# A change to a kernel

A Trainium2 kernel in Tile. Each change is traced through the code before it is run; then its result is given, and at the end why.

## The inputs

From the reference program:

~~~python
D_MODEL = 1024
BATCH = 1
SEQ = 512
DEPTH = 2
CHUNK = 64
N_A_LAYERS = DEPTH // 2
N_B_LAYERS = DEPTH - N_A_LAYERS
EPS = 1e-6
MA_HEADS = 8
MA_QK = 64
MA_V = D_MODEL // MA_HEADS
MA_CONV = 4
MA_QK_COLS = 2 * MA_HEADS * MA_QK
MA_PROJ = MA_QK_COLS + 2 * D_MODEL + 2 * MA_HEADS
SB_HEADS = 16
SB_DIM = D_MODEL // SB_HEADS
SB_BLOCK = 128
PEER_HEADS = 8
PEER_NKEYS = 128
PEER_EXPERTS = PEER_NKEYS * PEER_NKEYS
PEER_QDIM = 256
PEER_TOPK = 16
PEER_BLOCK = 128
kernel_name = 'hybrid_mlstm_stickbreaking_peer'
_drawn_inputs = setup_inputs
def setup_inputs(seed: int = 0) -> dict:
    key = jax.random.key(seed)
    ks = jax.random.split(key, 24)
    f32 = jnp.float32
    d = D_MODEL
    def nrm(k, shape, scale):
        return jax.random.normal(k, shape, f32) * scale
    def gain(k, shape):
        return 1.0 + 0.02 * jax.random.normal(k, shape, f32)
    if_base = jnp.concatenate([jnp.zeros((MA_HEADS,), f32), jnp.linspace(3.0, 6.0, MA_HEADS, dtype=f32)])
    return {
        'x': nrm(ks[0], (BATCH, SEQ, d), 1.0),
        'c': nrm(ks[1], (BATCH, d), 1.0),
        'ada_w': nrm(ks[2], (DEPTH, d, 6 * d), 0.5 * d ** -0.5),
        'ada_b': nrm(ks[3], (DEPTH, 6 * d), 0.01),
        'norm_mix_g': gain(ks[4], (DEPTH, d)),
        'norm_ffn_g': gain(ks[5], (DEPTH, d)),
        'ma_w_in': nrm(ks[6], (N_A_LAYERS, d, MA_PROJ), d ** -0.5),
        'ma_conv_w': nrm(ks[7], (N_A_LAYERS, MA_CONV, MA_QK_COLS), MA_CONV ** -0.5),
        'ma_b_if': if_base + nrm(ks[8], (N_A_LAYERS, 2 * MA_HEADS), 0.1),
        'ma_hnorm_g': gain(ks[9], (N_A_LAYERS, MA_HEADS, MA_V)),
        'ma_w_out': nrm(ks[10], (N_A_LAYERS, d, d), d ** -0.5),
        'kv_ada_w': nrm(ks[11], (d, 2 * d), 0.5 * d ** -0.5),
        'kv_ada_b': nrm(ks[12], (2 * d,), 0.01),
        'kv_norm_g': gain(ks[13], (d,)),
        'kv_w': nrm(ks[14], (d, 2 * d), d ** -0.5),
        'k_norm_g': gain(ks[15], (SB_DIM,)),
        'sb_w_q': nrm(ks[16], (N_B_LAYERS, d, d), d ** -0.5),
        'sb_q_norm_g': gain(ks[17], (N_B_LAYERS, SB_DIM)),
        'sb_w_out': nrm(ks[18], (N_B_LAYERS, d, d), d ** -0.5),
        'peer_w_q': nrm(ks[19], (DEPTH, d, PEER_HEADS * PEER_QDIM), d ** -0.5),
        'peer_sub_keys': nrm(ks[20], (DEPTH, 2, PEER_NKEYS, PEER_QDIM // 2), (PEER_QDIM // 2) ** -0.5),
        'peer_u': nrm(ks[21], (DEPTH, PEER_EXPERTS, d), d ** -0.5),
        'peer_v': nrm(ks[22], (DEPTH, PEER_EXPERTS, d), PEER_HEADS ** -0.5),
    }
def setup_inputs(seed=0):
    import zlib
    import numpy as np
    out = dict(_drawn_inputs(seed))
    spreads = {}
    factors = {'ada_b': 3.67,
     'norm_mix_g': 7.136,
     'norm_ffn_g': 4.581,
     'ma_hnorm_g': 8.0,
     'kv_ada_b': 8.0,
     'kv_norm_g': 8.0,
     'k_norm_g': 8.0,
     'sb_q_norm_g': 8.0}
    for name, (base, spread) in spreads.items():
        noise = np.random.default_rng([zlib.crc32(name.encode()), seed]).standard_normal(out[name].shape)
        drawn = base * np.exp(spread * noise) if base else spread * noise
        out[name] = __import__('jax').numpy.asarray(drawn.astype(out[name].dtype))
    for name, factor in factors.items():
        out[name] = (out[name] * factor).astype(out[name].dtype)
    return out
~~~

## The kernel

This version passes the check below. Parts that the changes do not touch are left out, as marked.

~~~python
from contextlib import ExitStack
import concourse.bass as bass
import concourse.tile as tile
from concourse import mybir
from concourse.masks import make_identity
F32 = mybir.dt.float32
F32R = mybir.dt.float32r
F16 = mybir.dt.float16
I32 = mybir.dt.int32
U32 = mybir.dt.uint32
AF = mybir.ActivationFunctionType
OP = mybir.AluOpType
AX = mybir.AxisListType
PSUM = bass.MemoryType.PSUM
DRAM = bass.MemoryType.DRAM
D = 1024
T = 512
KD = D // 128
EPS = 1e-6
NA = 128
LAYERS = 2
NGT = 1
ND = T - 128 * NGT
T0 = T - ND
NSUB = ND // 32
KPRE = 56
UROUTE = 230
UCHUNK = 22
RCHUNK = 2.2
KSB = 12
GSTEP = (6, 5, 4, 3, 2)
HLB = 4
CHUNK = 8
ROWS8 = ((0, 0), (0, 8), (1, 0), (2, 0))
NB4 = 13
NCAND = 8 * len(ROWS8) + 4 * NB4
GSCALE = 16384.0
MAGIC = 12582912.0
NEG = -3.0e38
TAP = None
def body(tc, nc, A, ctx):
    V, S, G, PE = nc.vector, nc.scalar, nc.gpsimd, nc.tensor
    const = ctx.enter_context(tc.tile_pool(name="const", bufs=1))
    xp = ctx.enter_context(tc.tile_pool(name="xp", bufs=1))
    wp = ctx.enter_context(tc.tile_pool(name="wp", bufs=3))
    dram = ctx.enter_context(tc.tile_pool(name="dram", bufs=1, space=DRAM))
    psA = ctx.enter_context(tc.tile_pool(name="psA", bufs=2, space=PSUM))
    def pp():
        return psA.tile([128, 512], F32, name="pp")
    cc = const.tile([128, KD], F32, name="cc")
    nc.sync.dma_start(cc, A["c"])
    csil = const.tile([128, KD], F32, name="csil")
    S.activation(csil, cc, AF.Silu)
    adab = const.tile([128, 14, KD], F32, name="adab")
    nc.sync.dma_start(adab[:, 0:12], A["ada_b"])
    nc.sync.dma_start(adab[:, 12:14], A["kv_ada_b"])
    mod = const.tile([128, 14, KD], F32, name="mod")
    gn = const.tile([128, 5, KD], F32, name="gn")
    nc.sync.dma_start(gn, A["gains"])
    geff = const.tile([128, 5, KD], F32, name="geff")
    ones = const.tile([128, 128], F32, name="ones")
    V.memset(ones, 1.0)
    eps = const.tile([128, 1], F32, name="eps")
    V.memset(eps, EPS)
    rt = const.tile([128, 4], F32, name="rt")
    scrap = const.tile([128, 1], F32, name="scrap")
    ident = const.tile([128, 128], F32, name="ident")
    make_identity(nc, ident)
    x = [xp.tile([128, T], F32, name=f"x{k}") for k in range(KD)]
    def hpair(pool):
        return [[pool.tile([128, T], F32R, name=f"h{a}{k}", bufs=1) for k in range(KD)] for a in "hl"]
    background = []
    def tick(n):
        for _ in range(min(n, len(background))):
            background.pop(0)()
    def split(hi, lo, src, eng):
        S.copy(hi, src)
        eng.tensor_tensor(lo, src, hi.bitcast(F32), op=OP.subtract)
    def wload(ap, eng):
        raw = wp.tile([128, 1024], F32, name="wraw")
        nc.sync.dma_start(raw, ap)
        hi = wp.tile([128, 1024], F32R, name="whi", bufs=HLB)
        lo = wp.tile([128, 1024], F32R, name="wlo", bufs=HLB)
        split(hi, lo, raw, eng)
        return hi, lo
    def proj(ps, w, h, t0=0):
        (hi, lo), (hh, hl) = w, h
        n = 0
        for k in range(KD):
            ws = slice(k * 128, (k + 1) * 128)
            for a, b in ((hi, hh), (hi, hl), (lo, hh)):
                PE.matmul(ps, a[:, ws], b[k][:, t0:T], start=n == 0, stop=n == 3 * KD - 1)
                n += 1
    def proj_v(ap, vt, pool, h, ticks=0):
        hh, hl = h
        for half in range(2):
            pv = [pool.tile([128, 512], F32, name=f"pv{t}", bufs=1) for t in range(4)]
            for kk in range(4):
                hi, lo = wload(ap[half, kk], G)
                tick(ticks)
                for k2 in range(2):
                    k = 2 * kk + k2
                    ws = slice(k2 * 512, (k2 + 1) * 512)
                    for t in range(4):
                        ts = slice(t * 128, (t + 1) * 128)
                        for i, (a, b) in enumerate(((hh, hi), (hh, lo), (hl, hi))):
                            PE.matmul(pv[t], a[k][:, ts], b[:, ws], start=k == 0 and i == 0, stop=k == KD - 1 and i == 2)
            for t in range(4):
                S.copy(vt[t][:, half * 512:(half + 1) * 512], pv[t])
    def ada(j, ap, pool, ring=None, flush=False):
        def start():
            acc[j] = pool.tile([128, 1024], F32, name="acc", bufs=2)
        def part(k):
            raw = ring[k % len(ring)] if ring else pool.tile([128, 1024], F32, name="araw", bufs=2)
            nc.sync.dma_start(raw, ap[k])
            if k == 0:
                V.tensor_scalar(acc[j], raw, csil[:, 0:1], None, op0=OP.mult)
            else:
                V.scalar_tensor_tensor(acc[j], raw, csil[:, k:k + 1], acc[j], op0=OP.mult, op1=OP.add)
        def end():
            ps = pp()
            for k in range(KD):
                PE.matmul(ps[:, k:k + 1], acc[j][:, k * 128:(k + 1) * 128], ones[:, 0:1], start=True, stop=True)
            V.tensor_tensor(mod[:, j], ps[:, 0:KD], adab[:, j], op=OP.add)
            if j in scale_of:
                gain(scale_of[j], j)
        def step(k):
            def run():
                if k == 0:
                    start()
                part(k)
                if k == KD - 1:
                    ends.append(end)
                if ends and (k == 3 or k == KD - 1 and flush):
                    ends.pop(0)()
            return run
        return [step(k) for k in range(KD)]
    acc, sums, ends = {}, {}, []
    scale_of = {1: 0, 4: 1, 7: 2, 10: 3, 13: 4}
    def gain(i, j):
        V.scalar_tensor_tensor(geff[:, i], mod[:, j], 1.0, gn[:, i], op0=OP.add, op1=OP.mult)
    def square(ss, k, pool, eng=None):
        if k == 0 and eng:
            sums[0] = pool.tile([128, T], F32, name="sqs", bufs=1)
            S.activation(sums[0], x[k], AF.Square)
            return
        sq = pool.tile([128, T], F32, name="sq", bufs=2)
        S.activation(sq, x[k], AF.Square)
        if eng and k < KD - 2:
            eng.tensor_tensor(sums[0], sums[0], sq, op=OP.add)
            return
        for a in ([sums[0]] if eng and k == KD - 2 else []) + [sq]:
            for t in range(4):
                PE.matmul(ss[:, t:t + 1], a[:, t * 128:(t + 1) * 128], ones[:, 0:1],
                          start=t == 0 and a is (sums[0] if eng else sq) and k == (KD - 2 if eng else 0),
                          stop=k == KD - 1 and t == 3)
    def sqrt_ahead():
        S.activation(scrap, eps, AF.Sqrt)
    def rstd(ss, pin=False):
        S.activation(rt, ss[:, 0:4], AF.Sqrt, bias=eps, scale=1.0 / D)
        r = V.reciprocal(rt, rt)
        if pin:
            tc.keep_in_program_order(r)
    def across(pool):
        pr = pp()
        for t in range(4):
            PE.matmul(pr[:, t * 128:(t + 1) * 128], rt[:, t:t + 1].to_broadcast([128, 128]), ident, start=True, stop=True)
        rr = pool.tile([128, T], F32, name="rr", bufs=1)
        V.tensor_copy(rr, pr)
        return rr
    def in_order():
        return tc.manual_schedule(engines={nc.vector.engine, nc.scalar.engine, nc.gpsimd.engine})
    def scaled(i, k, xa):
        S.activation(xa[k], x[k], AF.Copy, scale=geff[:, i, k:k + 1])
    def modulate(h, rr, i, xa, j, pool):
        for k in range(KD):
            u = pool.tile([128, T], F32, name="u", bufs=3)
            if k % 2:
                G.tensor_tensor(u, xa[k], rr, op=OP.mult)
            else:
                V.scalar_tensor_tensor(u, x[k], geff[:, i, k:k + 1], rr, op0=OP.mult, op1=OP.mult)
            sh = mod[:, j, k:k + 1]
            S.activation(h[0][k], u, AF.Identity, bias=sh)
            V.scalar_tensor_tensor(h[1][k], u, sh, h[0][k].bitcast(F32), op0=OP.add, op1=OP.subtract)
    def ada_of(l, j, pool, ring=None, flush=False):
        return ada(l * 6 + j, A["ada_w"][l, j], pool, ring, flush)
    def residual(e, ps, j):
        V.scalar_tensor_tensor(x[e], ps, mod[:, j, e:e + 1], x[e], op0=OP.mult, op1=OP.add)
    def out_proj(ap, j, h, pool, ticks=0):
        with tc.tile_pool(name="ss", bufs=1, space=PSUM) as sp:
            ss = sp.tile([128, 512], F32, name="ss")
            for e in range(KD):
                w = wload(ap[e], G)
                tick(ticks)
                ps = pp()
                proj(ps, w, h)
                residual(e, ps, j)
                square(ss, e, pool, G)
                if e == KD - 3:
                    sqrt_ahead()
            rstd(ss)
    def mlstm():
        with ExitStack() as st:
            keep = st.enter_context(tc.tile_pool(name="ml", bufs=1))
            s1 = st.enter_context(ExitStack())
            hin = s1.enter_context(tc.tile_pool(name="mlh", bufs=1))
            qk = [keep.tile([128, T], F32, name=f"qk{e}") for e in range(8)]
            vt = [keep.tile([128, D], F32, name=f"vt{t}") for t in range(4)]
            hx = hpair(hin)
            ahead = []
            with tc.tile_pool(name="nrm", bufs=1) as nrm:
                ss = pp()
                for k in range(KD):
                    square(ss, k, nrm)
                ms = ExitStack()
                ms.enter_context(tc.manual_schedule(engines={nc.tensor.engine, nc.vector.engine, nc.sync.engine}))
                for f in ada_of(0, 1, keep, vt):
                    f()
                rstd(ss)
                rr = across(nrm)
                for k in range(KD):
                    G.tensor_tensor(qk[k], x[k], rr, op=OP.mult)
                steps = ada_of(0, 0, keep, vt, True)
                for f in steps[:4]:
                    f()
                for k in range(KD):
                    S.activation(qk[k], qk[k], AF.Copy, scale=geff[:, 0, k:k + 1])
                for f in steps[4:]:
                    f()
                ahead += [wload(A["w_gate"], G), wload(A["w_qk"][0], G), wload(A["w_qk"][1], G)]
                for k in range(KD):
                    sh = mod[:, 0, k:k + 1]
                    S.activation(hx[0][k], qk[k], AF.Identity, bias=sh)
                    V.scalar_tensor_tensor(hx[1][k], qk[k], sh, hx[0][k].bitcast(F32), op0=OP.add, op1=OP.subtract)
                ms.close()
            for j in range(2, 6):
                background.extend(ada_of(0, j, keep))
            for j in range(2):
                background.extend(ada_of(1, j, keep))
            for j in range(2):
                background.extend(ada(12 + j, A["kv_ada_w"][j], keep, flush=j == 1))
            oc = keep.tile([128, 80], F32, name="oc")
            V.memset(oc, 0.0)
            V.memset(oc[:, 40:41], 1.0)
            cw = keep.tile([128, 8, 4], F32, name="cw")
            nc.sync.dma_start(cw, A["conv"])
            hg = keep.tile([128, 8], F32, name="hg")
            nc.sync.dma_start(hg, A["hnorm"])
            bif = keep.tile([8, 2], F32, name="bif")
            nc.sync.dma_start(bif, A["b_if"])
            sel = keep.tile([8, 8, 128], F32, name="sel")
# ... lines 252 to 254 left out
            row = early.enter_context(tc.tile_pool(name="mlrow", bufs=1))
            wk = early.enter_context(tc.tile_pool(name="mlc", bufs=2))
            if True:
                w = ahead.pop(0)
                ps = pp()
                proj(ps, w, hx)
                gi = row.tile([8, T], F32, name="gi")
                gf = row.tile([8, T], F32, name="gf")
# ... lines 263 to 266 left out
                lf = row.tile([8, T], F32, name="lf")
                S.activation(lf, gf, AF.Abs)
                S.activation(lf, lf, AF.Exp, scale=-1.0)
                S.activation(lf, lf, AF.Ln, bias=ones[0:8, 0:1])
                V.scalar_tensor_tensor(lf, gf, 0.0, lf, op0=OP.min, op1=OP.subtract)
                mt = row.tile([8, T], F32, name="mt")
                V.tensor_tensor_scan(mt, lf, gi, 0.0, OP.add, OP.max)
                bb = row.tile([8, T], F32, name="bb")
# ... lines 275 to 277 left out
                em = lf
                S.activation(em, mt, AF.Exp, scale=-1.0)
                rw = keep.tile([8, T], F32, name="rw")
                V.tensor_tensor(rw, bb, mt, op=OP.subtract)
                pairs = [(I, J) for I in range(4) for J in range(I, 4)]
                cb = row.tile([8, 10, 128], F32, name="cb")
                for n, (I, J) in enumerate(pairs):
                    if I == J:
                        s = slice(I * 128, (I + 1) * 128)
                        V.tensor_tensor(cb[:, n], gi[:, s], bb[:, s], op=OP.subtract)
                    else:
                        V.tensor_scalar(cb[:, n], cb[:, n - 1], bb[:, J * 128 - 1:J * 128], None, op0=OP.add)
            for e in range(8):
                w = ahead.pop(0) if ahead else wload(A["w_qk"][e], G)
                tick(2 if e > 1 else 0)
                ps = pp()
                proj(ps, w, hx)
                buf = wk.tile([128, T + 3], F32, name="cbuf")
                V.memset(buf[:, 0:3], 0.0)
                S.copy(buf[:, 3:T + 3], ps)
                cv = wk.tile([128, T], F32, name="cv")
# ... lines 299 to 306 left out
                PE.transpose(pc[:, 80 + J * 8:88 + J * 8], em[:, J * 128:(J + 1) * 128], ident[0:8, 0:8])
            cols = keep.tile([128, 14, 8], F32, name="cols")
            V.tensor_copy(cols.rearrange("p a b -> p (a b)"), pc[:, 0:112])
            early.close()
            wk = s1.enter_context(tc.tile_pool(name="mlw", bufs=2))
            with tc.tile_pool(name="mlpv", bufs=1, space=PSUM) as pvp:
                proj_v(A["w_v"], vt, pvp, hx, 3)
            og = [wk.tile([128, T], F32, name=f"og{e}", bufs=1) for e in range(8)]
            num = [keep.tile([128, T], F32, name=f"num{e}") for e in range(8)]
            def gate_steps():
                for e in range(8):
                    hi, lo = wload(A["w_o"][e], G)
                    ps = pp()
                    n = 0
                    for k in range(KD):
                        ws = slice(k * 128, (k + 1) * 128)
                        for a, b in ((hi, hx[0]), (hi, hx[1]), (lo, hx[0])):
                            PE.matmul(ps, a[:, ws], b[k], start=n == 0, stop=n == 3 * KD - 1)
                            n += 1
                            if n == 3 * KD:
                                S.copy(og[e], ps)
                            yield
            gates = gate_steps()
            def gate(n):
                for _ in range(n):
                    next(gates, None)
            with tc.tile_pool(name="mlps", bufs=1, space=PSUM) as pq:
                dn = pq.tile([40, T], F32, name="dn")
                def total(c, src):
                    PE.matmul(dn, oc[:, 40 - c:80 - c], src, start=c == 0, stop=c == 39)
                def rows_of(h):
                    rb = pq.tile([128, T], F32, name="rb", bufs=2)
                    PE.matmul(rb, sel[:, h], rw, start=True, stop=True)
                    return rb
                def scores_of(h, I):
                    e, r0 = h // 2, 64 * (h % 2)
                    rows = slice(r0, r0 + 64)
                    sp = pq.tile([128, T], F32, name="sp", bufs=2)
                    PE.matmul(sp[:, I * 128:T], qk[4 + e][rows, I * 128:I * 128 + 128], qk[e][rows, I * 128:T],
                              start=True, stop=True)
                    return sp
                def weights_of(h, I, rb, sp):
                    lo, s = I * 128, slice(I * 128, T)
                    Dm = wk.tile([128, T], F32, name="Dm")
                    for J in range(I, 4):
                        js = slice(J * 128, (J + 1) * 128)
                        n = pairs.index((I, J))
                        if I == J:
                            V.tensor_scalar(Dm[:, js], rb[:, js], cols[:, n, h:h + 1], 0.0, op0=OP.add, op1=OP.min)
                            S.activation(Dm[:, js], Dm[:, js], AF.Exp)
                        else:
                            S.activation(Dm[:, js], rb[:, js], AF.Exp, bias=cols[:, n, h:h + 1])
                    G.affine_select(Dm[:, lo:lo + 128], Dm[:, lo:lo + 128], pattern=[[1, 128]], compare_op=OP.is_ge,
                                    fill=0.0, base=0, channel_multiplier=-1)
                    Pm = wk.tile([128, T], F32, name=f"P{min(I, 1)}")
                    V.scalar_tensor_tensor(Pm[:, s], sp[:, s], 0.125, Dm[:, s], op0=OP.mult, op1=OP.mult)
                    return Pm
                ms = ExitStack()
                ms.enter_context(tc.manual_schedule(engines={nc.tensor.engine}))
                rb = rows_of(0)
                late = None
                for h in range(8):
                    tick(4)
                    pn = pq.tile([128, T], F32, name="pn")
                    sps = [scores_of(h, 0), scores_of(h, 1)]
                    P0 = None
                    for I in range(4):
                        Pm = weights_of(h, I, rb, sps[I])
                        gate(GSTEP[I])
                        if I == 0 and late:
                            total(32 + h - 1, late)
                        s = slice(I * 128, T)
                        PE.matmul(pn[:, s], vt[I][:, h * 128:(h + 1) * 128], Pm[:, s], start=I == 0, stop=I == 3)
                        if I < 2:
                            sps.append(scores_of(h, I + 2))
                        if I == 0:
                            P0 = Pm
                        else:
                            G.tensor_tensor(P0[:, s], P0[:, s], Pm[:, s], op=OP.add)
                    if h < 7:
# ... lines 387 to 390 left out
                    late = wk.tile([128, T], F32, name="cv")
# ... lines 392 to 396 left out
                rows2 = keep.tile([8, 2, T], F32, name="rows2")
# ... lines 398 to 403 left out
                dm = keep.tile([128, 4, 8], F32, name="dm")
# ... lines 405 to 415 left out
            keep2 = st.enter_context(tc.tile_pool(name="ml2", bufs=1))
            wk = st.enter_context(tc.tile_pool(name="mlw2", bufs=2))
            hout = hpair(keep2)
            with tc.tile_pool(name="mlps2", bufs=2, space=PSUM) as pq:
                for h in range(8):
                    rb = pq.tile([128, T], F32, name="rb")
# ... lines 422 to 424 left out
                    y = wk.tile([128, T], F32, name="cv")
                    V.tensor_tensor(y, num[h], rb, op=OP.mult)
                    split(hout[0][h], hout[1][h], y, (V, G)[h % 2])
            tick(len(background))
            out_proj(A["w_out"], 2, hout, wk)
    def stick():
        with ExitStack() as st:
            keep = st.enter_context(tc.tile_pool(name="sb", bufs=1))
            s1 = st.enter_context(ExitStack())
            hin = s1.enter_context(tc.tile_pool(name="sbh", bufs=1))
            wk = s1.enter_context(tc.tile_pool(name="sbw", bufs=2))
            hx = hpair(hin)
            hq = hpair(s1.enter_context(tc.tile_pool(name="sbq", bufs=1)))
            nrm = s1.enter_context(tc.tile_pool(name="sbn", bufs=1))
            kT = [keep.tile([128, T], F32, name=f"kT{e}") for e in range(8)]
            qT = [keep.tile([128, T], F32, name=f"qT{e}") for e in range(8)]
            for j in (2, 4, 3, 5):
                background.extend(ada_of(1, j, wk, flush=j == 5))
            with in_order():
                for k in range(1, KD, 2):
                    scaled(4, k, kT)
                rr = across(nrm)
                modulate(hx, rr, 4, kT, 12, nrm)
            g2 = keep.tile([128, 2], F32, name="g2")
            nc.sync.dma_start(g2, A["qk_gain"])
            V.tensor_scalar(g2[:, 1:2], g2[:, 1:2], 0.125, None, op0=OP.mult)
            oc = keep.tile([128, 2], F32, name="oc2")
# ... lines 452 to 454 left out
            vt = [keep.tile([128, D], F32, name=f"sv{t}") for t in range(4)]
            nq = keep.tile([128, 4, 16], F32, name="nq")
            rq = keep.tile([128, 4, 16], F32, name="rq")
            with tc.tile_pool(name="sbps", bufs=1, space=PSUM) as pq:
                ssk = pq.tile([128, 4, 16], F32, name="ssk")
                for e in range(8):
                    w = wload(A["w_k"][e], G)
                    tick(2 if e else 0)
                    ps = pp()
                    proj(ps, w, hx)
                    S.copy(kT[e], ps)
                    sq = wk.tile([128, T], F32, name="sq2")
                    S.activation(sq, kT[e], AF.Square)
                    for J in range(4):
                        PE.matmul(ssk[:, J, 2 * e:2 * e + 2], sq[:, J * 128:(J + 1) * 128], oc, start=True, stop=True)
                proj_v(A["kv_v"], vt, pq, hx, 1)
                for k in range(1, KD, 2):
                    scaled(2, k, qT)
                modulate(hq, rr, 2, qT, 6, nrm)
                rk = keep.tile([128, 4, 16], F32, name="rk")
                S.activation(rk, ssk, AF.Sqrt, bias=eps, scale=1.0 / 64.0)
                V.reciprocal(rk, rk)
                for e in range(8):
                    ps = pp()
                    rx = wk.tile([128, 4, 2, 64], F32, name="rx")
# ... lines 480 to 484 left out
                ssq = pq.tile([128, 4, 16], F32, name="ssq")
                for e in range(8):
                    w = wload(A["w_q"][e], G)
                    tick(2)
                    ps = pp()
                    proj(ps, w, hq)
                    S.activation(qT[e], ps, AF.Identity, scale=g2[:, 1:2])
                    sq = wk.tile([128, T], F32, name="sq2")
                    S.activation(sq, ps, AF.Square)
                    for J in range(4):
                        PE.matmul(ssq[:, J, 2 * e:2 * e + 2], sq[:, J * 128:(J + 1) * 128], oc,
                                  start=True, stop=True)
                S.activation(nq, ssq, AF.Sqrt, bias=eps, scale=1.0 / 64.0)
                V.reciprocal(rq, nq)
                V.tensor_scalar(nq, rq, -1.0, None, op0=OP.mult)
            tick(len(background))
            s1.close()
            wk = st.enter_context(tc.tile_pool(name="sbw2", bufs=2))
            oh, ol = hpair(wk)
            with tc.tile_pool(name="sbps2", bufs=1, space=PSUM) as pq:
                def scores(h):
# ... lines 506 to 508 left out
                    for J in range(4):
                        n = (J + 1) * 128
                        js = slice(J * 128, n)
                        z = pq.tile([128, T], F32, name="z", bufs=3)
                        PE.matmul(z[:, :n], qT[e][rows, js], kT[e][rows, :n], start=True, stop=True)
                        p = wk.tile([128, T], F32, name=f"p{J}")
                        m = wk.tile([128, T], F32, name="m", bufs=3)
                        S.activation(p[:, :n], z[:, :n], AF.Sigmoid, scale=rq[:, J, h:h + 1])
                        S.activation(m[:, :n], z[:, :n], AF.Sigmoid, scale=nq[:, J, h:h + 1])
                        G.affine_select(m[:, js], m[:, js], pattern=[[-1, 128]], compare_op=OP.is_gt, fill=1.0,
                                        base=0, channel_multiplier=1)
                        G.affine_select(p[:, js], p[:, js], pattern=[[-1, 128]], compare_op=OP.is_gt, fill=0.0,
                                        base=0, channel_multiplier=1)
                        ex = wk.tile([128, T + 1], F32, name="ex", bufs=3)
# ... lines 523 to 528 left out
                def mix(h, ps):
                    e, r0 = h // 2, 64 * (h % 2)
                    rows = slice(r0, r0 + 64)
                    aT = wk.tile([128, 4, T], F32, name="aT")
                    for J in range(4):
                        tp = pq.tile([128, 4, 128], F32, name="tp", bufs=2)
# ... lines 535 to 537 left out
                    po = pq.tile([128, T], F32, name="po")
                    for I in range(4):
                        s = slice(I * 128, T)
                        PE.matmul(po[:, s], vt[I][:, e * 128:(e + 1) * 128], aT[:, I, s], start=I == 0, stop=I == 3)
                    S.copy(oh[e][rows], po[rows])
                    V.tensor_tensor(ol[e][rows], po[rows], oh[e][rows].bitcast(F32), op=OP.subtract)
# ... lines 544 to 549 left out
    iota = const.tile([128, 128], F16, name="iota")
    G.iota(iota, pattern=[[1, 128]], base=0, channel_multiplier=0, allow_small_or_imprecise_dtypes=True)
    def bc(a, *dims):
        return a.to_broadcast([128, *dims])
    def top16(m, ix, s):
        V.max(m[:, 0:8], s)
        V.max_index(ix[:, 0:8], m[:, 0:8], s)
        V.match_replace(s, m[:, 0:8], s, NEG)
        V.max(m[:, 8:16], s)
        V.max_index(ix[:, 8:16], m[:, 8:16], s)
    def route(t, tv, ti, sc, gdst, out):
        cd = sc.tile([128, 8, NCAND], F32, name="cd")
# ... lines 562 to 568 left out
        gt = sc.tile([128, 8, 16], F32, name="gt")
        px = sc.tile([128, 8, 16], U32, name="px")
# ... lines 571 to 573 left out
        eg = sc.tile([128, 8, 16], F32, name="eg")
# ... lines 575 to 578 left out
        def small(name, dt=F32):
            return sc.tile([128, 128], dt, name=name)
        def floor(dst, src, step):
            V.tensor_scalar(dst, src, 1.0 / step, -0.5 + 0.5 / step, op0=OP.mult, op1=OP.add)
            V.tensor_scalar(dst, dst, MAGIC, None, op0=OP.add)
            V.tensor_scalar(dst, dst, MAGIC, None, op0=OP.subtract)
# ... lines 585 to 593 left out
        V.tensor_scalar(up, pf, 32.0, None, op0=OP.is_ge)
        yield 0.2
        V.tensor_scalar(d, f8, 1.0, 0.0, op0=OP.subtract, op1=OP.max)
# ... lines 597 to 599 left out
        V.tensor_tensor(e, e, up, op=OP.mult)
        yield 0.2
        V.tensor_tensor(ii, d, e, op=OP.add)
        yield 0.2
        V.tensor_scalar(e, f8, 1.0, 8.0, op0=OP.is_equal, op1=OP.mult)
# ... lines 605 to 607 left out
        V.tensor_tensor(d, d, e, op=OP.add)
# ... lines 609 to 611 left out
        V.tensor_tensor(e, e, d, op=OP.subtract)
        yield 0.2
        V.tensor_tensor(e, e, up, op=OP.mult)
        yield 0.2
        V.tensor_tensor(jj, d, e, op=OP.add)
        yield 0.2
        t16 = sc.tile([128, 16, 16], F16, name="t16")
# ... lines 619 to 621 left out
        for n, src in enumerate((ii, jj)):
            pd = sc.tile([128, 128, 2], F16, name="pd")
            V.tensor_copy(pd, bc(src[:, :, None], 128, 2))
            yield 0.2
            eq = sc.tile([128, 128, 16], F16, name="eq", bufs=1)
# ... lines 627 to 641 left out
        sm = sc.tile([128, 8], F32, name="sm")
        V.tensor_reduce(sm, eg, axis=AX.X, op=OP.add)
# ... lines 644 to 647 left out
        yield 0.2
        out.extend(res)
    def peer(l):
        U, Vw, Ur, Vr = A["u"][l], A["v"][l], A["u_rows"][l], A["v"][l].rearrange("a p d -> (a p) d")
        Gd = dram.tile([NSUB, 128, 128 * 32], F32, name=f"g{l}")
        with ExitStack() as st:
            kp = st.enter_context(tc.tile_pool(name="pk", bufs=1))
            ap = st.enter_context(tc.tile_pool(name="pact", bufs=2))
            htok = [kp.tile([128, D], F32, name=f"htok{i}") for i in range(NGT)]
            pidx = [kp.tile([128, 128], I32, name=f"pidx{i}") for i in range(NGT)]
            pg = [kp.tile([128, 128], F32, name=f"pg{i}") for i in range(NGT)]
            spill = [kp.tile([128, ND], F32, name=f"sp{a}") for a in range(KSB)]
            spd = [dram.tile([128, ND], F32, name=f"spd{l}_{a}") for a in range(KSB, KPRE)]
            h = hpair(kp)
            with tc.tile_pool(name="pnrm", bufs=1) as nrm:
                xa = [nrm.tile([128, T], F32, name=f"xa{k}") for k in range(KD)]
                with in_order():
                    for k in range(1, KD, 2):
                        scaled(l * 2 + 1, k, xa)
                    rr = across(nrm)
                    modulate(h, rr, l * 2 + 1, xa, l * 6 + 3, nrm)
            h0 = [kp.tile([128, KD, 128], F32, name=f"h0{i}") for i in range(NGT)]
            for i in range(NGT):
# ... lines 671 to 673 left out
            def act_steps(a, ga):
                hi, lo = wload(U[a], G)
                ps = pp()
                n = 0
                for k in range(KD):
                    ws = slice(k * 128, (k + 1) * 128)
                    for p, q in ((hi, h[0]), (hi, h[1]), (lo, h[0])):
                        PE.matmul(ps[:, :ND], p[:, ws], q[k][:, T0:T], start=n == 0, stop=n == 3 * KD - 1)
                        n += 1
                        if n == 3 * KD:
                            S.activation(ga, ps[:, :ND], AF.Gelu)
                        yield
            def act(a, ga):
                for _ in act_steps(a, ga):
                    pass
            def early_acts():
                for a in range(KPRE):
                    if a < KSB:
                        yield from act_steps(a, spill[a])
                    else:
                        ga = ap.tile([128, ND], F32, name="ga")
                        yield from act_steps(a, ga)
                        nc.scalar.dma_start(spd[a - KSB], ga)
            with ExitStack() as s1:
                pq = s1.enter_context(tc.tile_pool(name="pps", bufs=1, space=PSUM))
                lst = s1.enter_context(tc.tile_pool(name="plst", bufs=1))
                tv = [lst.tile([128, 16, 16], F32, name=f"tv{t}") for t in range(4)]
                ti = [lst.tile([128, 16, 16], U32, name=f"ti{t}") for t in range(4)]
                with tc.tile_pool(name="pq", bufs=2) as sc:
                    keys = sc.tile([128, 2, 128], F32, name="keys", bufs=1)
                    nc.sync.dma_start(keys, A["keys"][l])
                    for e in range(16):
# ... lines 706 to 708 left out
                        qf = sc.tile([128, T], F32, name="qf")
                        S.copy(qf, ps)
                        sp = pq.tile([128, 4, 128], F32, name="sp", bufs=2)
                        for t in range(4):
                            PE.matmul(sp[:, t], qf[:, t * 128:(t + 1) * 128], keys[:, e % 2], start=True, stop=True)
                        sf = sc.tile([128, 4, 128], F32, name="sf", bufs=4)
# ... lines 715 to 717 left out
                sc = s1.enter_context(tc.tile_pool(name="psc", bufs=1))
                gp = s1.enter_context(tc.tile_pool(name="pg", bufs=2))
                i4 = bc(iota.rearrange("p (a b) -> p a b", b=2)[:, None], CHUNK, 64, 2)
                def pairs(o):
                    return o.rearrange("p t (a b) -> p t a b", b=2)
                acts = early_acts()
                def run(n):
                    for _ in range(n):
                        next(acts, None)
                s1.enter_context(tc.manual_schedule(engines={nc.tensor.engine, nc.vector.engine}))
                def routed(t):
                    gg = sc.tile([128, 128], F32, name="gg")
                    keys = []
                    yield from route(t, tv[t], ti[t], sc, gg, keys)
                    tp = pq.tile([128, 3, 128], F32, name="tp")
                    for i, s in enumerate((*keys, gg)):
                        PE.transpose(tp[:, i], s, ident)
                    aT, bT, gh, gl = (lst.tile([128, 128, 2], F16, name=n, bufs=2) for n in ("aT", "bT", "gh", "gl"))
                    gs = sc.tile([128, 128], F32, name="gs")
                    yield 0.5
                    V.tensor_copy(aT, bc(tp[:, 0][:, :, None], 128, 2))
                    V.tensor_copy(bT, bc(tp[:, 1][:, :, None], 128, 2))
                    yield 0.7
                    V.tensor_scalar(gs, tp[:, 2], GSCALE, None, op0=OP.mult)
                    V.tensor_copy(gh, bc(gs[:, :, None], 128, 2))
                    V.tensor_tensor(gl, bc(gs[:, :, None], 128, 2), gh, op=OP.subtract)
                    heads[t] = aT, bT, gh, gl
                    yield 0.7
                def gathered(t):
                    keys = []
                    yield from route(t, tv[t], ti[t], sc, pg[t], keys)
                    V.scalar_tensor_tensor(pidx[t], keys[0], 128.0, keys[1], op0=OP.mult, op1=OP.add)
                    yield 0.2
                def advance(gen, us):
                    while us > 0:
                        d = next(gen, None)
                        if d is None:
                            return
                        us -= d
                heads = {}
                gen = routed(NGT)
                advance(gen, 24)
                run(UROUTE)
                advance(gen, 1e9)
                for i in range(NGT):
                    for q in range(2):
                        ps = pp()
# ... lines 765 to 767 left out
                for t in range(NGT, 4):
                    gen = routed(t + 1) if t < 3 else gathered(0)
                    aT, bT, gh, gl = heads[t]
                    for sub in range(4):
                        stg = gp.tile([128, 128, 32], F32, name="stg")
                        for c in range(32 // CHUNK):
                            o = sub * 32 + c * CHUNK
                            def dup(s):
                                return bc(s[:, o:o + CHUNK][:, :, None, :], CHUNK, 64, 2)
                            oB = gp.tile([128, CHUNK, 128], F16, name="oB", bufs=3)
                            oA = gp.tile([128, CHUNK, 128], F16, name="oA", bufs=1)
                            oH = gp.tile([128, CHUNK, 128], F16, name="oH", bufs=3)
                            oL = gp.tile([128, CHUNK, 128], F16, name="oL", bufs=3)
                            V.tensor_tensor(pairs(oB), i4, dup(bT), op=OP.is_equal)
                            V.tensor_tensor(pairs(oA), i4, dup(aT), op=OP.is_equal)
                            V.tensor_tensor(pairs(oH), pairs(oA), dup(gh), op=OP.mult)
                            V.tensor_tensor(pairs(oL), pairs(oA), dup(gl), op=OP.mult)
                            advance(gen, RCHUNK)
                            run(UCHUNK)
                            for j in range(CHUNK // 4):
                                gps = pq.tile([128, 4, 128], F32, name="gps", bufs=2)
                                for i in range(4):
                                    n = 4 * j + i
                                    PE.matmul(gps[:, i], oB[:, n], oH[:, n], start=True, stop=False)
                                    PE.matmul(gps[:, i], oB[:, n], oL[:, n], start=False, stop=True)
                                k = c * CHUNK + 4 * j
                                S.activation(stg[:, :, k:k + 4].rearrange("p a t -> p t a"), gps, AF.Copy,
                                             scale=1.0 / GSCALE)
                        nc.scalar.dma_start(Gd[(t - NGT) * 4 + sub], stg.rearrange("p a t -> p (a t)"))
                    advance(gen, 1e9)
                run(24 * KPRE)
            with ExitStack() as s1:
                yq = s1.enter_context(tc.tile_pool(name="py", bufs=1, space=PSUM))
                vp = s1.enter_context(tc.tile_pool(name="pv", bufs=2))
                nt = ND // 128
                y = [[yq.tile([128, 512], F32, name=f"y{t}_{d}") for d in range(2)] for t in range(nt)]
                pre, post = list(range(KPRE // 4)), list(range(KPRE // 4, NA // 4))
                order = []
                for n, g in enumerate(post):
                    order.append(g)
                    while pre and len(pre) > (KPRE // 4) * (1 - (n + 1) / len(post)):
                        order.append(pre.pop(0))
                order += pre
                uw = [vp.tile([128, 128], F32, name=f"uw{i}", bufs=1) for i in range(NGT)]
                yt = [vp.tile([128, D], F32, name=f"yt{i}", bufs=1) for i in range(NGT)]
                def gather(rows, i, n):
                    r = vp.tile([128, D], F32, name="rows", bufs=4)
                    tc.keep_in_program_order(G.indirect_dma_start(
                        out=r, out_offset=None, in_=rows,
                        in_offset=bass.IndirectOffsetOnAxis(ap=pidx[i][:, n:n + 1], axis=0)))
                    return r
                def gather_u(i, n):
                    r = gather(Ur, i, n)
                    V.scalar_tensor_tensor(r, r, 1.0, htok[i], op0=OP.mult, op1=OP.mult, accum_out=uw[i][:, n:n + 1])
                def gather_w(i):
                    S.activation(uw[i], uw[i], AF.Gelu)
                    V.tensor_tensor(uw[i], uw[i], pg[i], op=OP.mult)
                def gather_v(i, n):
                    r = gather(Vr, i, n)
                    if n == 0:
                        V.tensor_scalar(yt[i], r, uw[i][:, 0:1], None, op0=OP.mult)
                    else:
                        V.scalar_tensor_tensor(yt[i], r, uw[i][:, n:n + 1], yt[i], op0=OP.mult, op1=OP.add)
                todo = []
                for i in range(NGT):
                    todo += [(gather_u, i, n) for n in range(128)] + [(gather_w, i)] + [(gather_v, i, n) for n in range(128)]
                total, spread, step = len(todo), NA - KPRE - 2, 0
                flat = [4 * g + i for g in order for i in range(4)]
                gbs = {}
                def gload(g):
                    gbs[g] = vp.tile([128, NSUB, 128], F32, name="gb")
                    nc.sync.dma_start(gbs[g], Gd[:, :, g * 128:(g + 1) * 128].rearrange("s p c -> p s c"))
                def weights(a):
                    if a % 4 == 0:
                        gload(a // 4)
                    if a < KSB:
                        ga = spill[a]
                    else:
                        ga = ap.tile([128, ND], F32, name="ga")
                        if a < KPRE:
                            nc.sync.dma_start(ga, spd[a - KSB])
                        else:
                            act(a, ga)
                    W = vp.tile([128, ND], F32, name="W")
                    V.tensor_tensor(W.rearrange("p (s t) -> p s t", t=32), ga.rearrange("p (s t) -> p s t", t=32),
                                    gbs[a // 4][:, :, (a % 4) * 32:(a % 4) * 32 + 32], op=OP.mult)
                    Wh = vp.tile([128, ND], F32R, name="Wh")
                    Wl = vp.tile([128, ND], F32R, name="Wl")
# ... lines 856 to 858 left out
                for n, a in enumerate(flat):
                    vh, vl = wload(Vw[a], V)
                    Wh, Wl = nxt
                    if n + 1 < NA:
                        nxt = weights(flat[n + 1])
                        step += flat[n + 1] >= KPRE
                    while todo and len(todo) > total * (1 - step / spread):
                        f, *args = todo.pop(0)
                        f(*args)
                    for t in range(nt):
                        ts = slice(t * 128, (t + 1) * 128)
                        for i, (wa, vb) in enumerate(((Wh, vh), (Wh, vl), (Wl, vh))):
                            for d in range(2):
                                PE.matmul(y[t][d], wa[:, ts], vb[:, d * 512:(d + 1) * 512], start=n == 0 and i == 0,
                                          stop=n == NA - 1 and i == 2)
                for f, *args in todo:
                    f(*args)
# ... lines 876 to 879 left out
                for t in range(nt):
                    o = vp.tile([128, D], F32, name="rows", bufs=4)
# ... lines 882 to 884 left out
                for k in range(KD):
                    ps = pp()
                    for t in range(4):
                        PE.transpose(ps[:, t * 128:(t + 1) * 128], ys[t][:, k * 128:(k + 1) * 128], ident)
                    residual(k, ps, l * 6 + 5)
                    if l + 1 < LAYERS:
                        square(y[0][0], k, vp, (V, G)[k % 2])
                if l + 1 < LAYERS:
                    rstd(y[0][0])
    for k in range(KD):
        nc.sync.dma_start(x[k], A["x"][:, k])
    mlstm()
    if TAP: TAP("mix0", nc, x)
# ... lines 898 to 904 left out
def layout(inputs):
    import numpy as np
    I = {k: np.asarray(v) for k, v in inputs.items()}
    def cc(a):
        return np.ascontiguousarray(a)
    def wt(w):
        return cc(w.reshape(8, 128, w.shape[1] // 128, 128).transpose(2, 1, 0, 3).reshape(-1, 128, 1024))
    def wv(w):
        return cc(w.reshape(4, 2, 128, 2, 512).transpose(3, 0, 2, 1, 4).reshape(2, 4, 128, 1024))
    def col(g):
        return cc(g.reshape(-1, 8, 128).transpose(2, 0, 1))
# ... lines 916 to 920 left out
    out = {
# ... lines 922 to 927 left out
        "ada_w": cc(I["ada_w"].reshape(2, 8, 128, 6, 1024).transpose(0, 3, 1, 2, 4)),
        "kv_ada_w": cc(I["kv_ada_w"].reshape(8, 128, 2, 1024).transpose(2, 0, 1, 3)),
        "conv": cc(I["ma_conv_w"][0].reshape(4, 8, 128).transpose(2, 1, 0)),
        "hnorm": cc(I["ma_hnorm_g"][0].T),
        "b_if": cc(I["ma_b_if"][0].reshape(2, 8).T),
        "w_gate": wt(gate)[0],
        "w_qk": wt(win[:, 0:1024]),
        "w_v": wv(win[:, 1024:2048]),
        "w_o": wt(win[:, 2048:3072]),
        "w_out": wt(I["ma_w_out"][0]),
# ... lines 938 to 950 left out
def build(nc, arrays):
    A = {n: nc.dram_tensor("in_" + n, a.shape, mybir.dt.from_np(a.dtype), kind="ExternalInput").ap()
         for n, a in arrays.items()}
    A["out"] = nc.dram_tensor("out_x", (128, 8, 512), F32, kind="ExternalOutput").ap()
    for n in ("u", "u_rows", "v"):
        A[n] = [A[f"{n}{l}"] for l in range(LAYERS)]
    with tile.TileContext(nc, schedule_with_timeline_sim=True) as tc:
        with ExitStack() as ctx:
            body(tc, nc, A, ctx)
def kernel(**inputs):
    import numpy as np
    import concourse.bacc as bacc
    from concourse.bass_utils import run_bass_kernel_spmd as run
    arrays = layout(inputs)
    nc = bacc.Bacc("TRN2", target_bir_lowering=False, num_devices=1)
    build(nc, arrays)
    r = run(nc, [{"in_" + n: a for n, a in arrays.items()}], core_ids=[0])
    o = r.results[0]["out_x"]
    return np.ascontiguousarray(o.transpose(1, 0, 2).reshape(1024, 512).T)[None]
~~~

## The check

Each version is built for the chip and then run in the instruction-level simulator with its race detector on. The run must end, and the outputs must be finite and agree with the reference within bounds. A version can fail by a data race, a semaphore race, a deadlock, NaN or inf, wrong values, a read of memory that it has not written, or a refusal by the build. The simulator fills memory that was never written with NaN and refuses most reads of bytes that still belong to an earlier tile. Tile gives a tile its slot at its first write; tiles of one tag take their slots in the order in which the code first writes them, while other ready work may be reordered; a deadlock over slots is found when the kernel is built.

## Change 1, to the kernel above

~~~diff
--- before.py
+++ after.py
@@ -27,7 +27,7 @@
 UROUTE = 230
 UCHUNK = 22
 RCHUNK = 2.2
-KSB = 12
+KSB = 9
 GSTEP = (6, 5, 4, 3, 2)
 HLB = 4
 CHUNK = 8
@@ -109,12 +109,15 @@
                 S.copy(vt[t][:, half * 512:(half + 1) * 512], pv[t])
     def ada(j, ap, pool, ring=None, flush=False):
         def start():
-            acc[j] = pool.tile([128, 1024], F32, name="acc", bufs=2)
+            acc[j] = (apool[0] if pool is wp else pool).tile([128, 1024], F32, name="acc", bufs=1 if pool is wp else 2)
         def part(k):
-            raw = ring[k % len(ring)] if ring else pool.tile([128, 1024], F32, name="araw", bufs=2)
+            raw = ring[k % len(ring)] if ring else pool.tile([128, 1024], F32, name="wraw" if pool is wp else "araw",
+                                                             bufs=3 if pool is wp else 2)
             nc.sync.dma_start(raw, ap[k])
             if k == 0:
-                V.tensor_scalar(acc[j], raw, csil[:, 0:1], None, op0=OP.mult)
+                first = V.tensor_scalar(acc[j], raw, csil[:, 0:1], None, op0=OP.mult)
+                if j in (2, 8):
+                    tc.keep_in_program_order(first)
             else:
                 V.scalar_tensor_tensor(acc[j], raw, csil[:, k:k + 1], acc[j], op0=OP.mult, op1=OP.add)
         def end():
@@ -135,7 +138,7 @@
                     ends.pop(0)()
             return run
         return [step(k) for k in range(KD)]
-    acc, sums, ends = {}, {}, []
+    acc, sums, ends, apool = {}, {}, [], [None]
     scale_of = {1: 0, 4: 1, 7: 2, 10: 3, 13: 4}
     def gain(i, j):
         V.scalar_tensor_tensor(geff[:, i], mod[:, j], 1.0, gn[:, i], op0=OP.add, op1=OP.mult)
@@ -171,7 +174,7 @@
     def in_order():
         return tc.manual_schedule(engines={nc.vector.engine, nc.scalar.engine, nc.gpsimd.engine})
     def scaled(i, k, xa):
-        S.activation(xa[k], x[k], AF.Copy, scale=geff[:, i, k:k + 1])
+        tc.keep_in_program_order(S.activation(xa[k], x[k], AF.Copy, scale=geff[:, i, k:k + 1]))
     def modulate(h, rr, i, xa, j, pool):
         for k in range(KD):
             u = pool.tile([128, T], F32, name="u", bufs=3)
@@ -234,11 +237,7 @@
                     V.scalar_tensor_tensor(hx[1][k], qk[k], sh, hx[0][k].bitcast(F32), op0=OP.add, op1=OP.subtract)
                 ms.close()
             for j in range(2, 6):
-                background.extend(ada_of(0, j, keep))
-            for j in range(2):
-                background.extend(ada_of(1, j, keep))
-            for j in range(2):
-                background.extend(ada(12 + j, A["kv_ada_w"][j], keep, flush=j == 1))
+                background.extend(ada_of(0, j, keep, flush=j == 5))
             oc = keep.tile([128, 80], F32, name="oc")
             V.memset(oc, 0.0)
             V.memset(oc[:, 40:41], 1.0)
@@ -289,7 +288,7 @@
                         V.tensor_scalar(cb[:, n], cb[:, n - 1], bb[:, J * 128 - 1:J * 128], None, op0=OP.add)
             for e in range(8):
                 w = ahead.pop(0) if ahead else wload(A["w_qk"][e], G)
-                tick(2 if e > 1 else 0)
+                tick(2 if e else 0)
                 ps = pp()
                 proj(ps, w, hx)
                 buf = wk.tile([128, T + 3], F32, name="cbuf")
@@ -310,7 +309,7 @@
             early.close()
             wk = s1.enter_context(tc.tile_pool(name="mlw", bufs=2))
             with tc.tile_pool(name="mlpv", bufs=1, space=PSUM) as pvp:
-                proj_v(A["w_v"], vt, pvp, hx, 3)
+                proj_v(A["w_v"], vt, pvp, hx, 1)
             og = [wk.tile([128, T], F32, name=f"og{e}", bufs=1) for e in range(8)]
             num = [keep.tile([128, T], F32, name=f"num{e}") for e in range(8)]
             def gate_steps():
@@ -366,7 +365,7 @@
                 rb = rows_of(0)
                 late = None
                 for h in range(8):
-                    tick(4)
+                    tick(1)
                     pn = pq.tile([128, T], F32, name="pn")
                     sps = [scores_of(h, 0), scores_of(h, 1)]
                     P0 = None
@@ -755,6 +754,12 @@
                             return
                         us -= d
                 heads = {}
+                if l == 0:
+                    apool[0] = sc
+                    for j in range(2):
+                        background.extend(ada_of(1, j, wp))
+                    for j in range(2):
+                        background.extend(ada(12 + j, A["kv_ada_w"][j], wp, flush=j == 1))
                 gen = routed(NGT)
                 advance(gen, 24)
                 run(UROUTE)
@@ -783,6 +788,7 @@
                             V.tensor_tensor(pairs(oH), pairs(oA), dup(gh), op=OP.mult)
                             V.tensor_tensor(pairs(oL), pairs(oA), dup(gl), op=OP.mult)
                             advance(gen, RCHUNK)
+                            tick(1 if c != 1 else 0)
                             run(UCHUNK)
                             for j in range(CHUNK // 4):
                                 gps = pq.tile([128, 4, 128], F32, name="gps", bufs=2)
@@ -795,6 +801,7 @@
                                              scale=1.0 / GSCALE)
                         nc.scalar.dma_start(Gd[(t - NGT) * 4 + sub], stg.rearrange("p a t -> p (a t)"))
                     advance(gen, 1e9)
+                tick(len(background))
                 run(24 * KPRE)
             with ExitStack() as s1:
                 yq = s1.enter_context(tc.tile_pool(name="py", bufs=1, space=PSUM))
@@ -888,7 +895,7 @@
                         PE.transpose(ps[:, t * 128:(t + 1) * 128], ys[t][:, k * 128:(k + 1) * 128], ident)
                     residual(k, ps, l * 6 + 5)
                     if l + 1 < LAYERS:
-                        square(y[0][0], k, vp, (V, G)[k % 2])
+                        square(y[0][0], k, vp, G)
                 if l + 1 < LAYERS:
                     rstd(y[0][0])
     for k in range(KD):
~~~

### Trace

1. The diff, hunk by hunk.
- `KSB` 12 to 9: three fewer `sp{a}` tiles of [128, 384] F32, and three more DRAM `spd` tiles per layer.
- `ada`: with pool `wp`, `acc` comes from `apool[0]`, tag "acc", `bufs=1`. `raw` shares tag "wraw" with 3 slots. The first multiply of j 2 and 8 is kept in program order.
- `apool` is a new name, a list holding None.
- `scaled`: the ACT instruction is kept in program order.
- `mlstm`: background holds only j 2 to 5, with `flush` on 5. Ticks become 2 for e > 0, 1 in `proj_v`, and 1 per head.
- `peer(0)`: `apool[0] = sc`, and background gains j = 6, 7, 12, 13, with `flush` on 13.
- Chunk loop: `tick(1 if c != 1 else 0)`, then `tick(len(background))` before `run(24 * KPRE)`.
- `square` always passes `G`.

2. `KSB`. The kept tiles are `spill[0..8]`. `early_acts` writes `spill[a]` for a < 9 and `spd[a - KSB]` for 9 to 55, which are indices 0 to 46 of a list of 56 - 9 = 47. The read side, `nc.sync.dma_start(ga, spd[a - KSB])`, uses the same constant. Both sides agree. SBUF space: 3 x 1536 = 4608 bytes per partition are freed and one `acc` of 4096 bytes is added, so the sum in `peer` falls by 512 bytes.

3. `mlstm` ticks. Background has 4 x 8 = 32 steps. The e loop takes 7 x 2 = 14, `proj_v` takes 2 x 4 = 8 (22), and the heads take 8 (30). The remaining two go at `tick(len(background))` before `out_proj`. These tiles come from `keep`, so `acc` has 2 slots there, as before. At j = 5, k = 3 the end of j = 4 is popped. At k = 7 the end of j = 5 is appended and popped at once by `flush`. So `ends` is empty on leaving, and `mod[:, 2]` to `mod[:, 5]` are written before `out_proj` and `peer(0)` read them.

4. Are the moved values written before use? `mod[:, 6]`, `geff[:, 2]`, `mod[:, 12]` and `geff[:, 4]` are read in `stick`, by `modulate` and `scaled`. The printed parts place their writers in `peer(0)`. The lines calling `peer` and `stick` are left out, but `stick` continues with j of (2, 4, 3, 5) of layer 1, which fits a call after `peer(0)`. The chunk loop gives 3 ticks per `sub`, 12 per `t`, and 36 over t = 1, 2, 3, against 32 steps. Nothing is left over.

5. `raw` in `wp`. Tag "wraw" has 3 slots of the same [128, 1024] F32 shape in both uses. Each tile is written by a DMA and read by one V multiply, or by `split` for weights. No reader is postponed beyond its own step, so this ring holds no reader back by construction.

6. `acc` in `sc` with one slot. Is one slot enough, given that the reader of `acc[j]` is deferred? The reader is `end`: `PE.matmul(ps[:, k:k + 1], acc[j][:, k * 128:(k + 1) * 128], ones[:, 0:1], ...)`. At k = 7, `ends.append(end)` runs, and the pop condition is `k == 3 or k == KD - 1 and flush`. For j = 6 there is no flush, so its end is popped in step k = 3 of j = 7.

7. The trips by hand, at t = 1.
- sub 0: c = 0, 2, 3 run j = 6, k = 0, 1, 2.
- sub 1: k = 3 (`ends` is empty, nothing popped), 4, 5.
- sub 2: c = 0 and c = 2 run k = 6, 7. The end of j = 6 is queued. c = 3 runs j = 7, k = 0: `start()` makes a new "acc" tile and `V.tensor_scalar(acc[j], raw, csil[:, 0:1], ...)` is its first write.
- sub 3: c = 0 runs k = 1, c = 2 runs k = 2, c = 3 runs k = 3, and only here are the matmuls of the end of j = 6 emitted.

The dictionary keeps `acc[6]` and `acc[7]` apart, so those matmuls still name the first tile. With one slot, the first write of `acc[7]` needs the slot of `acc[6]`, which is not free until its last accessors, those eight matmuls, are done.

8. Could PE run those matmuls early? Their own inputs are ready after j = 6, k = 7. But the region is under `tc.manual_schedule(engines={nc.tensor.engine, nc.vector.engine})`, entered on `s1` before the loop, so both engines keep program order. On PE they stand behind the matmuls of sub 3, chunks c = 0 to 2: `PE.matmul(gps[:, i], oB[:, n], oH[:, n], ...)`. Those operands are written by V with `V.tensor_tensor(pairs(oB), i4, dup(bT), op=OP.is_equal)` and the multiplies for `oH`. In V's order those writes come after the blocked `V.tensor_scalar` of sub 2, c = 3.

9. The cycle: V's first write of `acc[7]` waits for the PE reads of `acc[6]`. PE waits in order for the sub 3 `gps` matmuls. Those wait for `oB` and `oH`, which V can issue only after that first write. Can `bufs=3` on `oB` and `oH` break it? No: the slots allow writing ahead, but V's instruction is behind the blocked one. The activation work in `run(UCHUNK)` does not move the end either, since it is also fixed on PE.

10. The old kernel had two "acc" slots, so `acc[7]` took the other slot while `acc[6]` awaited its reader. That is the property removed. The same pattern recurs for 7 to 12 and 12 to 13. Only j = 13 has `flush`.

11. `pp()` from `end` during a partial activation. With two banks, `ps` of the open group holds one. The end takes the other once the previous Gelu has read it, and that reader is already emitted. This place does not add a wait on a later instruction.

12. `keep_in_program_order` on `first` (j = 2, in `mlstm`; j = 8, in `stick`) does not touch j = 6 or 7. On `scaled`, odd k reads `x[k]` and `geff`, whose writers are emitted earlier: for layer 0's `peer`, `geff[:, 1]` comes from the end of j = 4. It stays consistent.

13. `square(y[0][0], k, vp, G)`: `sums[0]` and `sq` are SBUF tiles, so GpSimd touches no PSUM, which the Trainium skill forbids it. The adds for k = 1 to 5 now all run on one engine, and each depends on the last through `sums[0]`. The operands are legal.

14. Weighing. The left-out lines of `route` and `weights` do not alter the order of the printed `acc` accesses. The counts, the spill indices and the space hold. The single "acc" slot meets a reader emitted three steps after the next tile's first write, with V and PE both pinned to program order. That closes a cycle on every schedule, before any value is computed. The forecast is a deadlock over slots, found when the kernel is built.

Verdict before the run: it deadlocks (chance of passing: 4 in 100).

### Result

The version deadlocked.

~~~text
DeadlockException: Deadlock detected!
Tile acc_4645 (needed by I-4648, InstTensorScalarPtr from kernel.py::118) is waiting for a slot of tag 'acc' (without tag= or offset=, a tile's tag is its name) of pool 'psc' (bufs=1); all of that tag's slots are held by acc_3863.
Tile wraw_4854 (needed by I-4855, InstDMACopy from kernel.py::81) is waiting for a slot of tag 'wraw' (without tag= or offset=, a tile's tag is its name) of pool 'wp' (bufs=3); all of that tag's slots are held by wraw_4646, wraw_4711, wraw_4834.
If the tiles on a line above must be live at the same time, raise bufs= for their tag or give some of them another tag.
  line 973, in kernel: build(nc, arrays)
  line 964, in build: with tile.TileContext(nc, schedule_with_timeline_sim=True) as tc:
~~~

## Trying a fix

Steps 6 to 9 found this: `acc_4645` is `acc[7]`, I-4648 its first write, and `acc_3863` is `acc[6]`, holding psc's one slot. The wraw line likely follows: three raws stand behind I-4648. Reading `acc` before the next starts needs no second slot.

~~~diff
--- before.py
+++ after.py
@@ -135,5 +135,5 @@
                 if k == KD - 1:
                     ends.append(end)
-                if ends and (k == 3 or k == KD - 1 and flush):
+                if ends and (k == 3 or k == KD - 1 and (flush or pool is wp)):
                     ends.pop(0)()
             return run
~~~

For j = 6, 7, 12 and 13 the eight matmuls now come at k = 7, before the next `acc` is written, so waits over that slot point only backwards. The wraw reads then proceed too. Tile counts and SBUF space stay as they were. The earlier `pp()` takes a bank whose Gelu is already emitted. What remains is a fault the deadlock hid, such as space or the new pins; this seems less likely than a pass. Chance of passing: 85 in 100.

The patched version passed the check.

The build and the simulated run now pass with one `acc` slot, so the patch cures the fault; nothing ran on a chip. It gives up the delay before PE reads `acc` of j = 6, 7 and 12 in `peer`; j = 13 had none, through `flush`. "three raws stand behind I-4648" is wrong for `wraw_4646`, likely that instruction's own operand. In `mlstm` and `stick` `acc` keeps two slots and needs no mending. The other hunks were not tested alone.

## Why change 1 failed

The rule that decides the case, shown by the message and the code, is that a slot is freed only after all accesses to its tile. A last reader emitted after the next tile's first write therefore needs a second slot, or an earlier place, where work held ahead of that reader in program order waits for work held behind that write; here the `gps` matmuls of sub 3 wait for `oB` and `oH`. Before the change, `bufs=2` gave `acc` that second slot.

On a chip. The build stops while the instructions are being ordered, so no program exists and nothing reaches a chip.

The trace in hindsight. Steps 6 to 9 decided it and hold: the deferred `end`, the trips by hand, and the order pinned on both engines. The recounts hold: 14 + 8 + 8 = 30 of 32 steps in `mlstm`, 36 ticks against 32 steps in `peer`, 47 `spd` tiles, and 4608 - 4096 = 512 bytes.

Step 5 stopped short: it did not say that the 'wraw' ring fills once V is blocked, as the message's second line shows.

The patched version's pass bears out in the simulator steps 2, 12 and 13 on `KSB`, `scaled` and `square`, whose lines it keeps; for the `pp()` of j = 6, 7 and 12 it tests only the earlier place. It also clears the later pairs of step 10, 7 to 12 and 12 to 13. Step 4 rested partly on the unprinted call order.

To carry over. When a change leaves a tag fewer slots, find where the code emits the last reader of each tile, deferred closures included, and compare it with the first write of the tile that will take its slot, above all where the engines involved are held in program order.
